# A change to a kernel

A Trainium2 kernel in raw Bass. Each change is traced through the code before it is run; then its result is given, and at the end why.

## The inputs

From the reference program:

~~~python
D_MODEL = 1024
BATCH = 1
SEQ = 128
DEPTH = 2
DEC_BATCH = 1
DEC_SEQ = 128
PAST_LEN = 128
GRID_W = 64
N_LAYERS_A = (DEPTH + 1) // 2
N_LAYERS_B = DEPTH // 2
A_HEADS = 8
A_DQK = 128
A_DV = 256
A_QK = A_HEADS * A_DQK
A_VW = A_HEADS * A_DV
A_IN_COLS = 2 * A_QK + 2 * A_VW + 4 * A_HEADS
A_CONV = 5
A_CHUNK = 64
B_CONV = 31
D_FF = 3584
N_EXPERTS = 8
TOP_K = 2
EPS = 1e-6
POS_THETA = 10000.0
kernel_name = 'hybrid_mlstm_conformer_diffusion_step'
_drawn_inputs = setup_inputs
def setup_inputs(seed: int = 0) -> dict:
    key = jax.random.key(seed)
    ks = jax.random.split(key, 32)
    nrm = lambda k, shape, s: jax.random.normal(k, shape, jnp.float32) * s
    gain = lambda k, shape: 1.0 + nrm(k, shape, 0.02)
    D = D_MODEL
    return {
        'x_prompt': nrm(ks[0], (BATCH, SEQ, D), 1.0),
        'x_sample': nrm(ks[1], (DEC_BATCH, DEC_SEQ, D), 1.0),
        'state_C': nrm(ks[2], (DEC_BATCH, N_LAYERS_A, 2, A_HEADS, A_DQK, A_DV), 0.5),
        'state_n': nrm(ks[3], (DEC_BATCH, N_LAYERS_A, 2, A_HEADS, A_DQK), 0.5),
        'state_m': nrm(ks[4], (DEC_BATCH, N_LAYERS_A, 2, A_HEADS), 1.0),
        'c': nrm(ks[5], (DEC_BATCH, D), 1.0),
        'c_ctx': nrm(ks[6], (D,), 1.0),
        'w_ada': nrm(ks[7], (DEPTH, D, 6 * D), 0.5 * D ** -0.5),
        'b_ada': nrm(ks[8], (DEPTH, 6 * D), 0.02),
        'norm_mix': gain(ks[9], (DEPTH, D)),
        'norm_ffn': gain(ks[10], (DEPTH, D)),
        'a_w_in': nrm(ks[11], (N_LAYERS_A, D, A_IN_COLS), D ** -0.5),
        'a_w_conv': nrm(ks[12], (N_LAYERS_A, A_CONV, 2 * A_QK), A_CONV ** -0.5),
        'a_b_gate': jnp.array([0.0, 3.0, 0.0, 3.0], jnp.float32)[None, :, None]
                    + nrm(ks[13], (N_LAYERS_A, 4, A_HEADS), 0.1),
        'a_gn': gain(ks[14], (N_LAYERS_A, A_VW)),
        'a_w_out': nrm(ks[15], (N_LAYERS_A, A_VW, D), A_VW ** -0.5),
        'b_w_pw1': nrm(ks[16], (N_LAYERS_B, D, 2 * D), D ** -0.5),
        'b_w_dw': nrm(ks[17], (N_LAYERS_B, B_CONV, D), B_CONV ** -0.5),
        'b_b_dw': nrm(ks[18], (N_LAYERS_B, D), 0.02),
        'b_norm': gain(ks[19], (N_LAYERS_B, D)),
        'b_w_pw2': nrm(ks[20], (N_LAYERS_B, D, D), D ** -0.5),
        'ff_w1': nrm(ks[21], (N_LAYERS_A, D, 2 * D_FF), D ** -0.5),
        'ff_w2': nrm(ks[22], (N_LAYERS_A, D_FF, D), D_FF ** -0.5),
        'moe_router': nrm(ks[23], (N_LAYERS_B, D, N_EXPERTS), D ** -0.5),
        'moe_w1': nrm(ks[24], (N_LAYERS_B, N_EXPERTS, D, 2 * D_FF), D ** -0.5),
        'moe_w2': nrm(ks[25], (N_LAYERS_B, N_EXPERTS, D_FF, D), D_FF ** -0.5),
        'norm_out': gain(ks[26], (D,)),
    }
def setup_inputs(seed=0):
    import zlib
    import numpy as np
    out = dict(_drawn_inputs(seed))
    spreads = {}
    factors = {'state_C': 4.525,
     'state_n': 8.0,
     'state_m': 6.698,
     'norm_ffn': 4.118,
     'a_gn': 6.973,
     'b_b_dw': 8.0,
     'b_norm': 6.695,
     'norm_out': 2.791}
    for name, (base, spread) in spreads.items():
        noise = np.random.default_rng([zlib.crc32(name.encode()), seed]).standard_normal(out[name].shape)
        drawn = base * np.exp(spread * noise) if base else spread * noise
        out[name] = __import__('jax').numpy.asarray(drawn.astype(out[name].dtype))
    for name, factor in factors.items():
        out[name] = (out[name] * factor).astype(out[name].dtype)
    return out
~~~

## The kernel

This version passes the check below. Parts that the changes do not touch are left out, as marked.

~~~python
import numpy as np
import concourse.bass as bass
from concourse import mybir
from contextlib import ExitStack
P = 128
D = 1024
KD = D // P
G = 2
T = G * P
HEADS = 8
DV = 256
DVA = DV + 1
# ... lines 13 to 15 left out
EXPERTS = 8
# ... lines 17 to 19 left out
Q_SCALE = float(P) ** -0.5
ROWS = 32 * (DIR - 1) + HEADS
BIG = 1e30
SLOTS = 7
STAGE = 3072
MIX = 2048
ADA_STAGES = 2 * 6 * D // 256
# ... lines 27 to 49 left out
for _q in range(GROUPS):
    EXPERT_ROWS += [("gate", _q, _k, 0) for _k in range(KD)] + [("up", _q, _k, 0) for _k in range(KD)]
    if _q:
        EXPERT_ROWS += [("down", _q - 1, _c, _h) for _c in range(GC) for _h in range(2)]
EXPERT_ROWS += [("down", GROUPS - 1, _c, _h) for _c in range(GC) for _h in range(2)]
# ... lines 55 to 62 stand in the diff
W_BUFS = 4
FF_CUTS = 2 * FC
FRONT = CUT * ROW // P
def behind(row):
    return min(row // CUT + W_BUFS, CUTS)
# ... lines 68 to 80 left out
C_MASK = 2 * P
C_DESC = C_MASK + DIR * P
C_EPS = C_DESC + G * EXPERTS
C_TRI = C_EPS + 1
C_IOTA = C_TRI + P
# ... lines 86 to 92 stand in the diff
    ALU = mybir.AluOpType
    ACT = mybir.ActivationFunctionType
    X = mybir.AxisListType.X
    ctx = ExitStack()
    with ctx:
        def sb(name, *shape):
            return ctx.enter_context(nc.sbuf_tensor(name, list(shape), f32))
        def sem(name):
            return ctx.enter_context(nc.semaphore(name))
        ring = sb("ring", P, SLOTS, STAGE)
        x = sb("x", P, G, D)
        xn = sb("xn", P, G, D)
        hT = sb("hT", P, KD, T)
        gate_b = sb("gate_b", P, G * D)
        so = sb("so", P, 2 * HEADS, T)
# ... lines 108 to 118 left out
        rstd = sb("rstd", P, G)
        lnv = sb("lnv", P, G)
        small = sb("small", P, 16)
        root = sb("root", P, 4, G)
        f32r = mybir.dt.float32r
# ... lines 124 to 129 stand in the diff
            n = int(np.prod(shape))
            a = work[0:rows, at[0]:at[0] + n]
            at[0] += n
            assert at[0] <= WORK
            if len(shape) == 1:
                return a
            names = "abcd"[:len(shape)]
            return a.rearrange(f"p ({' '.join(names)}) -> p {' '.join(names)}",
                               **{k: v for k, v in zip(names, shape)})
        qkT = carve(2 * HEADS, T)
# ... lines 140 to 158 left out
        ca = carve(2, 2, T)
        eq = carve(2, 2, T)
# ... lines 161 to 163 left out
        fe = carve(2, T)
        fd = carve(T)
        pad31 = carve(KD, G, P + B_TAPS - 1)
        cv = carve(KD, T)
        odd = carve(T)
        z = carve(KD, T)
        ez = carve(KD, T)
        sqb = carve(2, T)
        rb = carve(T)
        assert at[0] <= WORK
        at[0] = 0
        work = so[:, :, :].rearrange("p c t -> p (c t)")
        ff_th = carve(2, T)
# ... lines 177 to 195 stand in the diff
        work = hT[:, :, :].rearrange("p k t -> p (k t)")
        gain_out = work[:, 0:D]
        th = carve(ROW)
        sg = carve(ROW)
        hid_tok = carve(ROW)
# ... lines 201 to 209 stand in the diff
        mask = cst[:, C_MASK:C_MASK + DIR * P].rearrange("p (d t) -> p d t", d=DIR)
        desc = cst[:, C_DESC:C_DESC + G * EXPERTS].rearrange("p (g e) -> p g e", g=G)
        eps = cst[:, C_EPS:C_EPS + 1]
        tri = cst[:, C_TRI:C_TRI + P]
        iota = cst[:, C_IOTA:C_IOTA + P]
        htok = xn
        first.close()
        def part(name, *shape):
            return ctx.enter_context(nc.sbuf_tensor(name, list(shape), f32r))
# ... lines 219 to 221 left out
        hid = part("hid", P, 4, ROW)
        hid_hi, hid_lo = hid[:, 0:2, :], hid[:, 2:4, :]
        hT_hi = hg[:, :, :, :].rearrange("p a k t -> p (a k t)").rearrange("p (k t) -> p k t", t=T)
        hT_lo = [hid[:, 2:4, :].rearrange("p a (k t) -> p (a k) t", t=T), part("hT_lo", P, KD // 2, T)[:, :, :]]
# ... lines 226 to 232 stand in the diff
        stage_used = sem("stage_used")
        cond_exp, cond_ready = sem("cond_exp"), sem("cond_ready")
        dve_chain, act_chain = sem("dve_chain"), sem("act_chain")
        x_ready, ss_ready, rstd_ready, hs_squared = sem("x_ready"), sem("ss_ready"), sem("rstd_ready"), sem("hs_squared")
        xn0_ready, xn1_ready, turned = sem("xn0_ready"), sem("xn1_ready"), sem("turned")
        hT0_ready, hT1_ready = sem("hT0_ready"), sem("hT1_ready")
        mod_ready = sem("mod_ready")
        gates_psum, gate_raw, gate_abs, gate_ln = sem("gates_psum"), sem("gate_raw"), sem("gate_abs"), sem("gate_ln")
        gate_M, gate_exps, nat_ready, cols_psum, cols_ready = (sem("gate_M"), sem("gate_exps"), sem("nat_ready"),
                                                               sem("cols_psum"), sem("cols_ready"))
        memsets = sem("memsets")
        proj_out, conv_done, qk_exp, qk_done, so_ready = (sem("proj_out"), sem("conv_done"), sem("qk_exp"),
                                                          sem("qk_done"), sem("so_ready"))
        front, tmp_ready, p_ready, s_ready, kw_ready = (sem("front"), sem("tmp_ready"), sem("p_ready"),
                                                        sem("s_ready"), sem("kw_ready"))
        num_done, qc_used, num_used, hn_ready = sem("num_done"), sem("qc_used"), sem("num_used"), sem("hn_ready")
        c0_in = [sem("c0_in0"), sem("c0_in1")]
        c_stored = [sem("c_stored0"), sem("c_stored1")]
        m_stored, m_ready, y_stored = sem("m_stored"), sem("m_ready"), sem("y_stored")
        hT_back, og_ready = sem("hT_back"), sem("og_ready")
        gateb_psum, gateb_ready = sem("gateb_psum"), sem("gateb_ready")
        u_done, e_done, act_done = sem("u_done"), sem("e_done"), sem("act_done")
        glu_exp, glu_done, cv_ready, sq_ready, ssq_done = (sem("glu_exp"), sem("glu_done"), sem("cv_ready"),
                                                           sem("sq_ready"), sem("ssq_done"))
        rb_ready, z_ready, ez_ready, zs_ready = sem("rb_ready"), sem("z_ready"), sem("ez_ready"), sem("zs_ready")
        route_psum, route_gap, route_exp = sem("route_psum"), sem("route_gap"), sem("route_exp")
# ... lines 259 to 267 stand in the diff
        block = ctx.enter_context(nc.Block())
        def slot(n):
            return n % SLOTS
        def ada_stage(a):
# ... lines 272 to 280 left out
        def _(sp):
            def load(src, base, count, width, first=0):
                def one(n, row, j):
                    sp.wait_ge(stage_used, n - SLOTS + 1)
                    sp.dma_start(ring[:, slot(base + j), 0:width],
                                 src[bass.ds(row, 1), :, :].rearrange("o p n -> (o p) n")
                                 ).then_inc(loaded[slot(base + j)], 16)
                turns = count // SLOTS
                if turns > 1:
                    with sp.Fori(0, turns) as i:
# ... lines 291 to 297 left out
            for n in range(SLOTS):
                if n == 2:
                    sp.dma_start(x[:, :, :], x_in).then_inc(x_in_s, 16)
                    sp.dma_start(gate[:, 1, :], pos).then_inc(pos_in, 16)
                    sp.dma_start(cst[:, :], consts).then_inc(cst_in, 16)
                sp.dma_start(ring[:, n, 0:MIX], mix[n]).then_inc(loaded[n], 16)
# ... lines 304 to 306 left out
            def expert_stage(m, row, j):
                sp.dma_start(ring[:, slot(ST_MOE + j), :], moe[bass.ds(row, 1), :, :].rearrange("o p n -> (o p) n")
                             ).then_inc(loaded[slot(ST_MOE + j)], 16)
# ... lines 310 to 312 left out
            with sp.Fori(1, (EXPERTS - 1) * FC // SLOTS) as i:
# ... lines 314 to 316 left out
            sp.wait_ge(plan_ready, 1)
            items = sp.value_load(plan[0:1, 7:8], min_val=1, max_val=1 + OVER)
            with sp.Fori(0, items) as k:
                e = sp.value_load(plan[0:1, bass.ds(k + 1, 1)], min_val=0, max_val=EXPERTS - 1)
                with sp.Fori(0, FC // SLOTS) as i:
                    for j in range(SLOTS):
                        sp.wait_ge(split_ready, k * CUTS + i * (2 * SLOTS)
                                   + (FF_CUTS + (EXPERTS - 1) * CUTS + 2 * (j - SLOTS + 1)))
# ... lines 325 to 342 stand in the diff
            def link(ins):
                n_chain[0] += 1
                ins.then_inc(act_chain, 1)
                act.wait_ge(act_chain, n_chain[0])
# ... lines 347 to 356 left out
            def norm_turn(q):
                square_sum(q)
                act.activation(xn[:, 0, :], x[:, 0, :], ACT.Copy, scale=rstd[:, 0:1]).then_inc(xn0_ready, 1)
# ... lines 360 to 367 left out
            def gate_copies(q):
                for i in range(4):
# ... lines 370 to 372 left out
                    act.activation(gate[:, i // 2, (i % 2) * 512:(i % 2 + 1) * 512], ps[:, i, :],
                                   ACT.Copy).then_inc(gateb_ready, 1)
# ... lines 375 to 378 left out
            for w in range(2):
                act.activation(rt[:, w, :, :], ps[0:ROWS, MISC, w * T:(w + 1) * T], ACT.Identity,
# ... lines 381 to 393 left out
            for s in range(N_IN):
                b = UB + s % 2
                act.wait_ge(stage_used, ST_IN + s + 1)
                if s < HEADS:
# ... lines 398 to 402 left out
                    act.activation(pad[:, s % 2, 1, :, 2:P + 2], ps[:, b, T:2 * T].rearrange("p (g t) -> p g t", g=G),
                                   ACT.Copy).then_inc(proj_out, 1)
                elif s < 2 * HEADS:
                    act.activation(vaug[:, :, s - HEADS, 0:DV], ps[:, b, :].rearrange("p (g v) -> p g v", g=G),
                                   ACT.Copy).then_inc(proj_out, 1)
# ... lines 408 to 424 left out
            for it in range(ITS):
# ... lines 426 to 429 left out
                if g == 0:
                    if h >= 2:
                        act.wait_ge(c_stored[h % 2], 16 * (h // 2))
                    act.activation(stc[:, h % 2, :, :], ps[:, QB:QB + 2, 0:DVA], ACT.Copy).then_inc(qc_used, 1)
# ... lines 434 to 448 left out
            def ff_high(c, j):
                n = ST_FF + c
                act.wait_ge(loaded[slot(n)], 16 * (n // SLOTS + 1))
# ... lines 452 to 456 left out
                act.activation(w_hi[:, (2 * c + j) % W_BUFS, :], ring[:, slot(n), j * CUT * ROW:(j + 1) * CUT * ROW],
                               ACT.Copy).then_inc(hi_ready, 1)
# ... lines 459 to 464 left out
            for b in range(2):
                ks = slice(4 * b, 4 * b + 4)
                act.wait_ge(hT0_ready, 8 + 4 * b + 4)
                act.wait_ge(hT1_ready, 8 + 4 * b + 4)
                act.activation(hT_hi[:, ks, :], hT[:, ks, :], ACT.Copy).then_inc(hT_hi_ready, 1)
            gate_copies(1)
            for c in range(FC):
                for j in range(2):
                    if c + 1 < FC:
                        ff_high(c + 1, j)
                    if j == 0:
                        act.wait_ge(u_done, c + 1)
                        act.activation(ff_th[:, c % 2, :], ps[:, UB + c % 2, 0:T], ACT.Tanh, scale=0.5
# ... lines 478 to 480 left out
            for s in range(N_PW1):
                act.wait_ge(stage_used, pw1_stage(s) + 1)
                act.activation(fe[:, s % 2, :], ps[:, UB + s % 2, T:2 * T], ACT.Tanh, scale=0.5).then_inc(glu_exp, 1)
# ... lines 484 to 492 left out
            link(act.activation(rb, ps[:, YB, 0:T], ACT.Ln, scale=1.0 / D, bias=eps))
# ... lines 494 to 500 left out
            act.activation(tk[:, 3, :], tk[:, 2, :], ACT.Exp).then_inc(route_exp, 1)
            for b in range(2):
                act.wait_ge(htok_psum, b + 1)
                act.activation(htok[:, 0, b * 512:(b + 1) * 512], ps[:, YB + b, :], ACT.Copy).then_inc(htok_ready0, 1)
            def hg_high(i):
                act.wait_ge(gathered, i + 1)
                act.activation(hg_hi, ps[:, UB:UB + 2, :].rearrange("p b (k t) -> p (b k) t", k=4), ACT.Copy
                               ).then_inc(hg_hi_ready, 1)
            def last_output(i):
# ... lines 510 to 515 stand in the diff
            with act.Fori(0, items) as i:
# ... lines 517 to 526 stand in the diff
                            act.activation(th, ps[:, 2 * (q % 2), :], ACT.Tanh, scale=0.5).then_inc(e_done, 1)
                        if s == behind(TURN_ROW[q]):
                            act.wait_ge(hid_turned, i * GROUPS + (q + 1))
                            act.activation(hid_hi[:, q % 2, :], ps[:, 6, :], ACT.Copy).then_inc(hid_hi_ready, 1)
                    if s == behind(GATHER_ROW):
                        hg_high(i + 1)
                    if s < CUTS:
                        sl = slot(ST_MOE + s // 2)
                        if s % 2 == 0:
                            act.wait_ge(loaded[sl], i * (16 * FC // SLOTS) + 16 * ((ST_MOE + s // 2) // SLOTS + 1))
                        act.wait_ge(stage_used, i * CUTS + (ST_MOE + s - W_BUFS + 1))
                        act.activation(w_hi[:, s % W_BUFS, :], ring[:, sl, s % 2 * CUT * ROW:(s % 2 + 1) * CUT * ROW],
                                       ACT.Copy).then_inc(hi_ready, 1)
            last_output(items)
            act.wait_ge(act_done, items * GROUPS + FC)
            act.dma_start(gain_out, norm_out).then_inc(no_in, 16)
            square_sum(4)
            act.activation(xn[:, 0, :], x[:, 0, :], ACT.Copy, scale=rstd[:, 0:1]).then_inc(xn0_ready, 1)
# ... lines 545 to 553 left out
        def _(dve):
            n_chain = [0]
            def link(ins):
                n_chain[0] = n_chain[0] + 1
                ins.then_inc(dve_chain, 1)
                dve.wait_ge(dve_chain, n_chain[0])
            STT, TT, TS = dve.scalar_tensor_tensor, dve.tensor_tensor, dve.tensor_scalar
            def rsqrt(out, total, n, width, last=None):
                v, y, t = (root[:, i, 0:width] for i in range(3))
                bits = mybir.dt.int32
                link(TS(v, total, 1.0 / n, EPS, ALU.mult, ALU.add))
                link(TS(t.bitcast(bits), v.bitcast(bits), 1, None, ALU.logical_shift_right))
                link(TS(y.bitcast(bits), t.bitcast(bits), -1.0, float(0x5F3759DF), ALU.mult, ALU.add))
                for step in range(3):
                    link(TT(t, y, y, ALU.mult))
                    link(STT(t, t, -0.5, v, ALU.mult, ALU.mult))
                    end = STT(out if step == 2 else y, t, 1.5, y, ALU.add, ALU.mult)
# ... lines 571 to 576 left out
            TT(silu_c[:, :], vec[:, V_COND:V_COND + KD * G], ce[:, :], ALU.mult).then_inc(cond_ready, 1)
            dve.wait_ge(x_in_s, 16)
            dve.wait_ge(pos_in, 16)
            TT(x[:, 1, :], x[:, 1, :], gate[:, 1, :], ALU.add).then_inc(x_ready, 1)
            def modulation(hv):
# ... lines 582 to 594 left out
                else:
                    TT(mod[:, v, ks, :], src, bias, ALU.add).then_inc(mod_ready, 1)
            def square_sum(q):
# ... lines 598 to 600 left out
                rsqrt(rstd[:, :], ss[:, :], D, G).then_inc(rstd_ready, 1)
                dve.wait_ge(rstd_ready, q + 1)
            def norm(q):
                dve.wait_ge(x_ready, q + 1)
                square_sum(q)
                TS(xn[:, 1, :], x[:, 1, :], rstd[:, 1:2], None, ALU.mult).then_inc(xn1_ready, 1)
            def norm_turn(q):
                if q > 0:
                    norm(q)
                for b in range(2):
# ... lines 611 to 613 left out
                    for i in range(4):
                        k = 4 * b + i
                        TS(hT[:, k, P:T], ps[:, YB + 2 + b, i * P:(i + 1) * P], scl[:, q, k, 1:2], mod[:, 3 * q, k, 1:2],
# ... lines 617 to 625 left out
            STT(rt[:, 4, :, :], rt[:, 3, :, :], -1.0, rt[:, 3, :, :], ALU.mult, ALU.min).then_inc(gate_abs, 1)
            dve.wait_ge(gate_ln, 1)
            link(STT(rt[:, 7, :, :], rt[:, 3, :, :], 0.0, rt[:, 6, :, :], ALU.min, ALU.subtract))
# ... lines 629 to 631 left out
            link(TT(row[:, 0:2, :], rt[:, 2, :, :], rt[:, 3, :, :], ALU.subtract))
            link(dve.tensor_tensor_scan(row[:, 6, :], one, row[:, 0, :], 0.0, ALU.mult, ALU.max))
            link(dve.tensor_tensor_scan(row[:, 7, :], one, row[:, 1, :], rc[:, 2:3], ALU.mult, ALU.max))
            link(TS(small[0:ROWS, 0:1], row[:, 6, P - 1:P], -1.0, None, ALU.mult))
            TT(rt[:, 4, :, :], rt[:, 3, :, :], row[:, 6:8, :], ALU.add).then_inc(gate_M, 1)
# ... lines 637 to 641 left out
            def conv_qk(s):
# ... lines 643 to 645 left out
                for t in range(A_TAPS):
                    for j in range(2):
# ... lines 648 to 650 left out
                        ins = (TS(out, src, w, None, ALU.mult) if t == 0 else STT(out, src, w, out, ALU.mult, ALU.add))
                    if t < A_TAPS - 1:
                        link(ins)
                ins.then_inc(conv_done, 1)
            def silu_qk(s):
# ... lines 656 to 661 stand in the diff
                    silu_qk(s - 1)
            silu_qk(HEADS - 1)
            dve.wait_ge(cols_psum, 1)
            gate_cols = ps[:, MISC, 0:6 * ROWS].rearrange("p (q r) -> p q r", q=6)
            dve.tensor_copy(col, gate_cols)
            link(TS(kscale, gate_cols[:, 4:6, :], 0.5, None, ALU.mult))
            TS(kscale[:, 0, :], kscale[:, 0, :], Q_SCALE, None, ALU.mult).then_inc(cols_ready, 1)
            for s in range(2 * HEADS, N_IN):
                i = 2 * (s - 2 * HEADS)
                dve.wait_ge(proj_out, s + 1)
                TS(so[:, i:i + 2, :], so[:, i:i + 2, :], 1.0, 0.5, ALU.add, ALU.mult).then_inc(so_ready, 1)
            def masked(it):
                dve.wait_ge(front, it + 1)
                TT(tmp[:, it % 2, :, :], ps[:, UB + it % 2, P:3 * P].rearrange("p (d t) -> p d t", d=DIR), mask,
                   ALU.add).then_inc(tmp_ready, 1)
            def out_gate(it):
                h, g = it // 2, it % 2
                dve.wait_ge(hT_back, it + 1)
                for c in range(2):
                    f = 2 * h + c
                    o = so[:, f, g * P:(g + 1) * P]
                    ins = STT(o, ps[:, UB + it % 2, c * P:(c + 1) * P], vec[:, V_GN + f:V_GN + f + 1], o,
# ... lines 684 to 688 left out
            for it in range(ITS):
                h, g = it // 2, it % 2
                b = UB + it % 2
# ... lines 692 to 696 left out
                for d in range(DIR):
                    ins = STT(sT[:, it % 2, d, :], pe_[:, it % 2, d, :], 0.25 * Q_SCALE, ps[:, b, 0:P], ALU.mult,
# ... lines 699 to 731 left out
                STT(hs, src[:, 1, 0:DV], small[:, 15:16], h0, ALU.mult, ALU.add).then_inc(num_used, 1)
# ... lines 733 to 736 left out
                TS(hn, hs, small[:, 6:7], None, ALU.mult).then_inc(hn_ready, 1)
# ... lines 738 to 741 left out
            def residual(q, last_stage, scale=1.0):
# ... lines 743 to 748 left out
                TT(x[:, :, :], x[:, :, :], gate, ALU.add).then_inc(x_ready, 1)
            def ff_low(c, j):
                n = 2 * c + j
                dve.wait_ge(hi_ready, n + 1)
                TT(w_lo[:, n % W_BUFS, :], ring[:, slot(ST_FF + c), j * CUT * ROW:(j + 1) * CUT * ROW],
                   w_hi[:, n % W_BUFS, :].bitcast(f32), ALU.subtract).then_inc(split_ready, 1)
# ... lines 755 to 758 left out
            for b in range(2):
                ks = slice(4 * b, 4 * b + 4)
                dve.wait_ge(hT_hi_ready, b + 1)
                TT(hT_lo[b], hT[:, ks, :], hT_hi[:, ks, :].bitcast(f32), ALU.subtract).then_inc(hT_lo_ready, 1)
# ... lines 763 to 777 left out
            for s in range(N_PW1):
# ... lines 779 to 786 left out
                for t in range(B_TAPS):
# ... lines 788 to 791 left out
                    elif t == 1:
                        ins = TS(to, src, w, None, ALU.mult)
                    else:
                        dve.wait_ge(dve_chain, begun + t - 1)
                        ins = STT(to, src, w, to, ALU.mult, ALU.add)
                    ins.then_inc(dve_chain, 1)
                n_chain[0] = begun + B_TAPS
                dve.wait_ge(dve_chain, n_chain[0])
                TT(out, out, even_odd[1], ALU.add).then_inc(cv_ready, 1)
# ... lines 801 to 804 left out
            for k in range(KD + 2):
                if k < KD:
                    STT(z[:, k, :], cv[:, k, :], vec[:, V_BNORM + k:V_BNORM + k + 1], rb, ALU.mult, ALU.mult
                        ).then_inc(z_ready, 1)
                if k >= 2:
                    dve.wait_ge(ez_ready, k - 1)
                    STT(z[:, k - 2, :], ez[:, k - 2, :], 1.0, z[:, k - 2, :], ALU.add, ALU.mult
# ... lines 812 to 814 left out
            def bc(a):
                return a.unsqueeze(2).to_broadcast([P, G, EXPERTS])
            dve.wait_ge(route_psum, 1)
            link(dve.tensor_copy(lg, ps[:, MISC, 0:G * EXPERTS].rearrange("p (g e) -> p g e", g=G)))
            cur = lg
            for j in range(2):
                link(dve.tensor_reduce(tk[:, j, :], cur, X, ALU.max))
                link(TT(key, cur, bc(tk[:, j, :]), ALU.is_equal))
                link(TT(key, key, desc, ALU.mult))
                link(dve.tensor_reduce(tk[:, 4 + j, :], key, X, ALU.max))
                link(TT(oh[:, j, :, :], desc, bc(tk[:, 4 + j, :]), ALU.is_equal))
                if j == 0:
                    link(STT(l2, oh[:, 0, :, :], -3e38, lg, ALU.mult, ALU.add))
                    cur = l2
            TT(sel, oh[:, 0, :, :], oh[:, 1, :, :], ALU.add).then_inc(sel_ready, 1)
            TT(tk[:, 2, :], tk[:, 1, :], tk[:, 0, :], ALU.subtract).then_inc(route_gap, 1)
            for b in range(2):
                dve.wait_ge(htok_psum, b + 3)
                dve.tensor_copy(htok[:, 1, b * 512:(b + 1) * 512], ps[:, YB + 2 + b, :]).then_inc(htok_ready1, 1)
            dve.wait_ge(route_exp, 1)
# ... lines 835 to 877 stand in the diff
            link(TS(plan_f[:, 0:1], rank[:, EXPERTS - 1:EXPERTS], float(EXPERTS), None, ALU.add))
            link(TS(plan_f[:, 7:8], rank[:, EXPERTS - 1:EXPERTS], 1.0, None, ALU.add))
            dve.tensor_copy(plan[0:1, :], plan_f[0:1, :]).then_inc(plan_ready, 1)
            def hg_low(i):
# ... lines 882 to 905 stand in the diff
                            dve.wait_ge(e_done, i * GROUPS + (FC + q + 1))
                            n_chain[0] = i * GROUPS + (start + q)
                            link(STT(sg, th, 1.0, ps[:, b, :], ALU.add, ALU.mult))
                            STT(hid_tok, sg, 0.5, ps[:, b + 1, :], ALU.mult, ALU.mult).then_inc(act_done, 1)
                        if s == behind(TURN_ROW[q]):
                            dve.wait_ge(hid_hi_ready, i * GROUPS + (q + 1))
                            TT(hid_lo[:, q % 2, :], ps[:, 6, :], hid_hi[:, q % 2, :].bitcast(f32), ALU.subtract
                               ).then_inc(hid_ready, 1)
                    if s == behind(GATHER_ROW):
                        hg_low(i + 1)
                    if s < CUTS:
                        dve.wait_ge(hi_ready, i * CUTS + (FF_CUTS + s + 1))
# ... lines 918 to 940 stand in the diff
            no = gain_out
            STT(xn[:, 1, :], x[:, 1, :], rstd[:, 1:2], no, ALU.mult, ALU.mult).then_inc(fin_ready, 1)
            dve.wait_ge(xn0_ready, 5)
            TT(xn[:, 0, :], xn[:, 0, :], no, ALU.mult).then_inc(fin_ready, 1)
        @block.tensor
        def _(pe):
            def arrived(n, j=None):
                j = n if j is None else j
                sl = slot(j)
                turn = n // SLOTS if isinstance(n, int) else None
                assert turn is not None
                pe.wait_ge(loaded[sl], 16 * (turn + 1))
                return ring[:, sl, :]
            def ada(a, n):
# ... lines 955 to 960 left out
                for j in range(2):
                    c = (2 * (a % 2) + j) * P
                    for k in range(KD):
                        ins = pe.matmul(ps[:, MODB + hv % 2, c:c + P], w[:, k * 256 + j * P:k * 256 + (j + 1) * P],
                                        silu_c[:, k * G:(k + 1) * G].unsqueeze(2).to_broadcast([P, G, P // G]), start=(k == 0), stop=(k == KD - 1))
                ins.then_inc(stage_used, 1)
            def norm_turn(q):
                for g in range(G):
                    pe.wait_ge([xn0_ready, xn1_ready][g], q + 1)
                    for b in range(2):
                        for i in range(4):
                            k = 4 * b + i
                            ins = pe.transpose(ps[:, YB + 2 * g + b, i * P:(i + 1) * P], xn[:, g, k * P:(k + 1) * P],
                                               ident)
# ... lines 975 to 1130 left out
            def square_sum(s):
                pe.wait_ge(sq_ready, s + 1)
                pe.matmul(ps[:, YB, 0:T], ones, sqb[:, s % 2, :], start=(s == 0), stop=(s == N_PW1 - 1)
                          ).then_inc(ssq_done, 1)
            for s in range(N_PW1):
# ... lines 1136 to 1138 left out
                for j in range(2):
                    for k in range(KD):
                        ins = pe.matmul(ps[:, UB + s % 2, j * T:(j + 1) * T], w[:, (j * KD + k) * P:(j * KD + k + 1) * P],
# ... lines 1142 to 1154 left out
            for g in range(G):
                for k in range(KD):
                    ins = pe.matmul(ps[:, MISC, g * EXPERTS:(g + 1) * EXPERTS], tokens(hT, k, g), wr[:, k, :],
# ... lines 1158 to 1160 left out
            for g in range(G):
                for b in range(2):
                    for i in range(4):
                        ins = pe.transpose(ps[:, YB + 2 * g + b, i * P:(i + 1) * P], tokens(hT, 4 * b + i, g), ident)
                    ins.then_inc(htok_psum, 1)
            pe.wait_ge(sel_ready, 1)
            for g in range(G):
                pe.matmul(ps[:, MISC, g * EXPERTS:(g + 1) * EXPERTS], tri, sel[:, g, :], start=True, stop=(g == 0))
                if g == 1:
                    pe.matmul(ps[:, MISC, g * EXPERTS:(g + 1) * EXPERTS], ones, sel[:, 0, :], start=False, stop=True)
            for g in range(G):
                ins = pe.matmul(ps[:, MISC, G * EXPERTS:(G + 1) * EXPERTS], ones, sel[:, g, :], start=(g == 0),
# ... lines 1173 to 1196 stand in the diff
            with pe.Fori(0, items) as i:
                pe.wait_ge(hg_ready, i + 1)
                for r, (kind, q, k, half) in enumerate(EXPERT_ROWS):
                    s = r // CUT
# ... lines 1201 to 1203 left out
                    if kind == "down":
                        if (k, half) == (0, 0):
                            pe.wait_ge(hid_ready, i * GROUPS + (q + 1))
                            if q == 0:
                                pe.wait_ge(y_ready, i + 1)
                        c = slice(k * P, (k + 1) * P)
# ... lines 1210 to 1216 left out
                    if r in UP_END:
                        ins.then_inc(u_done, 1)
                    if r in TURN_ROW:
                        t = TURN_ROW.index(r)
                        pe.wait_ge(act_done, i * GROUPS + (FC + t + 1))
# ... lines 1222 to 1242 stand in the diff
    cst = np.zeros((P, C_ALL), np.float32)
    cst[:, C_ID:C_ID + P] = np.eye(P)
    cst[:, C_ONE:C_ONE + P] = 1.0
    j, t = np.arange(P)[:, None], np.arange(P)[None, :]
    cst[:, C_MASK:C_MASK + P] = np.where(j <= t, 0.0, BIG)
# ... lines 1248 to 1255 left out
    quarter = D // 4
    freqs = (np.float32(10000.0) ** (-np.arange(quarter, dtype=np.float32) / quarter)).astype(np.float32)
    ar, ac = r[:, None] * freqs, c[:, None] * freqs
    pos = np.zeros((P, D), np.float32)
    pos[:, :] = np.concatenate([np.sin(ar), np.cos(ar), np.sin(ac), np.cos(ac)], axis=-1)
    return cst, pos
def kernel(**inputs):
    import concourse.bacc as bacc
    from concourse.bass_utils import run_bass_kernel_spmd
    a = {k: np.asarray(v) for k, v in inputs.items()}
    def chunks(v):
        return v.reshape(-1, P).T
    cond = np.stack([a["c_ctx"], a["c"][0]], axis=0).reshape(G, KD, P).transpose(2, 1, 0).reshape(P, KD * G)
    vecs = np.concatenate([chunks(a["b_ada"]), chunks(a["norm_mix"]), chunks(a["norm_ffn"]), chunks(a["a_gn"]),
                           chunks(a["b_b_dw"]), chunks(a["b_norm"]), chunks(a["a_w_conv"]), chunks(a["b_w_dw"]),
                           cond], axis=1)
    consts, pos = _constants()
    rowc = np.zeros((ROWS, 4), np.float32)
    w_gate = np.zeros((P, KD, 2, ROWS), np.float32)
# ... lines 1275 to 1281 left out
    def columns(w, width):
        n = w.shape[1] // width
# ... lines 1284 to 1322 left out
~~~

## The check

Each version is built for the chip and then run in the instruction-level simulator with its race detector on. The run must end, and the outputs must be finite and agree with the reference within bounds. A version can fail by a data race, a semaphore race, a deadlock, NaN or inf, wrong values, a read of memory that it has not written, or a refusal by the build. The simulator fills memory that was never written with NaN and refuses most reads of bytes that still belong to an earlier tile. The race detector takes semaphore waits and drains, with what follows from them, as order. Queue order serves between TensorE's matmuls and transposes, except in the row-tile case below; on another engine it does not order a compute instruction's write after an earlier compute instruction's read, whatever the distance. It also counts as data races, when nothing orders them, two engines on one PSUM bank and 32-partition quadrant, reads included; two matmuls from different row tiles of one tiling mode into one bank and quadrant; and two Pool instructions in which different Q7 cores both read or both write the same 16 partitions, the cores being counted from each operand's start partition. A wait on an engine's compute instruction covers its earlier compute instructions. Most reads of SBUF or PSUM bytes last written under another tensor's name are refused, padding included.

## Change 1, to the kernel above

~~~diff
--- before.py
+++ after.py
@@ -55,8 +55,7 @@
 assert len(EXPERT_ROWS) == FC * PER
 UP_END = [EXPERT_ROWS.index(("up", _q, KD - 1, 0)) for _q in range(GROUPS)]
 TURN_ROW = [UP_END[_q] + (8 if _q < GROUPS - 1 else 5) for _q in range(GROUPS)]
-SCATTER_ROWS = [40, 46, 52, 58]
-BACK_ROW = 66
+STORED_CUT = 20
 GATHER_ROW = 156
 CUT = 3
 CUTS = len(EXPERT_ROWS) // CUT
@@ -86,7 +85,7 @@
 C_ALL = C_IOTA + P
 OVER = (2 * G * P - 1) // (P + 1)
 ITEMS = EXPERTS + OVER
-COLS = ITEMS + 1
+ZEROED = ITEMS + 1 + OVER
 def mlstm_conformer_kernel(nc, vecs, consts, rowc, x_in, pos, w_gate, w_router, mix, ff, moe, c0, norm_out,
                            y_out, c_out, m_out):
     f32 = mybir.dt.float32
@@ -124,6 +123,9 @@
         first = ExitStack()
         plan_f = sb("plan_f", P, 8)
         plan = ctx.enter_context(nc.sbuf_tensor("plan", [1, 8], mybir.dt.int32))
+        dest = ctx.enter_context(nc.sbuf_tensor("dest", [P, 2 * 2 * G], mybir.dt.uint32))
+        xg = nc.dram_tensor("xg", [(ITEMS + 1) * P, D], f32)
+        yg = nc.dram_tensor("yg", [(ITEMS + 1) * P, D], f32)
         work = first.enter_context(nc.sbuf_tensor("work", [P, WORK], f32))
         at = [0]
         def carve(*shape, rows=P):
@@ -177,19 +179,18 @@
         ff_sg = carve(2, T)
         fact = carve(2, T)
         at[0] = 0
-        acc = carve(G, D)
+        xi = carve(D)
         y_sb = carve(D)
-        pick = carve(G, P)
-        pick_w = carve(G, P)
-        back = carve(G, P)
         lg = carve(G, EXPERTS)
         l2 = carve(G, EXPERTS)
         oh = carve(2, G, EXPERTS)
         key = carve(G, EXPERTS)
         tk = carve(9, G)
         sel = carve(G, EXPERTS)
-        item_pos = carve(G, COLS)
-        item_comb = carve(G, COLS)
+        place = carve(G, EXPERTS)
+        spill = carve(G, EXPERTS)
+        chosen = carve(2, G, EXPERTS)
+        at_row = carve(2, G)
         over = carve(4, EXPERTS)
         assert at[0] <= 2 * HEADS * T
         at[0] = 0
@@ -201,9 +202,9 @@
         more = OVER + 1
         hit = carve(more, EXPERTS)
         hit_desc = carve(more, EXPERTS)
-        prod = carve(G, more, EXPERTS)
-        prod_comb = carve(G, more, EXPERTS)
-        has, who, first_slots = carve(more), carve(more), carve(G, more)
+        has, who = carve(more), carve(more)
+        zeros = qkT[:, 0:D // T, :].rearrange("p c t -> p (c t)")
+        picked = ring[:, 0:2, 0:G * D].rearrange("p j (g n) -> p j g n", g=G)
         gate = gate_b[:, 0:G * D].rearrange("p (g d) -> p g d", g=G)
         ident = cst[:, C_ID:C_ID + P]
         ones = cst[:, C_ONE:C_ONE + P]
@@ -226,7 +227,6 @@
         ff_hi, ff_lo = (hid[:, _n, :].rearrange("p (c t) -> p c t", t=T) for _n in range(2))
         ps = ctx.enter_context(nc.psum_tensor("ps", [P, 8, 512], f32))
         MODB, MISC, UB, YB, QB = 0, 1, 2, 4, 6
-        LAST_BANKS = 0, 1, 7, 6
         vec_in, cst_in, x_in_s, pos_in, late_in = sem("vec_in"), sem("cst_in"), sem("x_in_s"), sem("pos_in"), sem("late_in")
         no_in = sem("no_in")
         loaded = [sem(f"loaded{i}") for i in range(SLOTS)]
@@ -259,9 +259,11 @@
         fin_ready = sem("fin_ready")
         sel_ready, pos_psum, plan_ready = sem("sel_ready"), sem("pos_psum"), sem("plan_ready")
         htok_psum, htok_ready0, htok_ready1 = sem("htok_psum"), sem("htok_ready0"), sem("htok_ready1")
-        pick_ready, gathered, picks_used = sem("pick_ready"), sem("gathered"), sem("picks_used")
-        hg_hi_ready, hg_ready, back_ready = sem("hg_hi_ready"), sem("hg_ready"), sem("back_ready")
-        y_ready, scattered, acc_added = sem("y_ready"), sem("scattered"), sem("acc_added")
+        gathered, hg_hi_ready, hg_ready, y_ready = sem("gathered"), sem("hg_hi_ready"), sem("hg_ready"), sem("y_ready")
+        zeros_ready, xg_zeroed, dest_ready, xg_stored = (sem("zeros_ready"), sem("xg_zeroed"), sem("dest_ready"),
+                                                         sem("xg_stored"))
+        all_stored = sem("all_stored")
+        xi_in, yg_stored, picked_in = sem("xi_in"), sem("yg_stored"), [sem("picked_in0"), sem("picked_in1")]
         hi_ready, split_ready, front_used = sem("hi_ready"), sem("split_ready"), sem("front_used")
         hT_hi_ready, hT_lo_ready = sem("hT_hi_ready"), sem("hT_lo_ready")
         hid_turned, hid_hi_ready, hid_ready = sem("hid_turned"), sem("hid_hi_ready"), sem("hid_ready")
@@ -325,18 +327,49 @@
                         expert_stage(None, e * FC + i * SLOTS + j, j)
         @block.gpsimd
         def _(pool):
+            pool.memset(lnv[:, :], 0.0)
+            pool.memset(zeros, 0.0).then_inc(zeros_ready, 1)
             pool.memset(vaug[:, :, :, DV:DVA], 1.0).then_inc(memsets, 1)
             pool.wait_ge(x_ready, 1)
             pool.memset(pad[:, :, :, :, 0:2], 0.0).then_inc(memsets, 1)
             pool.memset(pad[:, :, :, :, P + 2:P + 4], 0.0).then_inc(memsets, 1)
+            pool.wait_ge(zeros_ready, 1)
+            pool.wait_ge(loaded[0], 16)
+            for i in range(ITEMS + 1):
+                pool.dma_start(xg[i * P:(i + 1) * P, :], zeros).then_inc(xg_zeroed, 16)
+            for i in range(EXPERTS + 1, ITEMS + 1):
+                pool.dma_start(yg[i * P:(i + 1) * P, :], zeros).then_inc(xg_zeroed, 16)
             for h in range(HEADS):
                 if h >= 2:
                     pool.wait_ge(num_done, 2 * (h - 2) + 2)
                 pool.dma_start(c0b[:, h % 2, :, :], c0[h]).then_inc(c0_in[h % 2], 16)
             pool.wait_ge(x_ready, 3)
             pool.memset(pad31, 0.0).then_inc(memsets, 1)
-            pool.memset(acc, 0.0).then_inc(acc_added, 1)
-            pool.memset(back, 0.0).then_inc(back_ready, 1)
+            pool.wait_ge(xg_zeroed, 16 * ZEROED)
+            pool.wait_ge(htok_ready0, 2)
+            pool.wait_ge(htok_ready1, 2)
+            pool.wait_ge(dest_ready, 1)
+            for j in range(2):
+                for g in range(G):
+                    n = j * G + g
+                    pool.indirect_dma_start(xg[:, :], bass.IndirectOffsetOnAxis(ap=dest[:, n:n + 1], axis=0),
+                                            htok[:, g, :], None).then_inc(xg_stored, 16)
+            pool.wait_ge(xg_stored, 64)
+            pool.dma_start(xi, xg[0:P, :]).then_inc(xi_in, 16)
+            pool.wait_ge(plan_ready, 1)
+            items = pool.value_load(plan[0:1, 0:1], min_val=EXPERTS, max_val=ITEMS)
+            with pool.Fori(0, items) as i:
+                pool.wait_ge(gathered, i + 1)
+                pool.dma_start(xi, xg[bass.ds((i + 1) * P, P), :]).then_inc(xi_in, 16)
+            pool.wait_ge(yg_stored, items * 16 + 16)
+            pool.tensor_tensor(lnv[:, :], lnv[:, :], lnv[:, :], ALU.add).then_inc(all_stored, 1)
+            pool.wait_ge(all_stored, 1)
+            for g in range(G):
+                for j in range(2):
+                    n = 2 * G + j * G + g
+                    pool.indirect_dma_start(picked[:, j, g, :], None, yg[:, :],
+                                            bass.IndirectOffsetOnAxis(ap=dest[:, n:n + 1], axis=0)
+                                            ).then_inc(picked_in[g], 16)
         @block.scalar
         def _(act):
             n_chain = [0]
@@ -510,6 +543,8 @@
                 act.wait_ge(stage_used, i * CUTS + ST_MOE)
                 act.activation(y_sb.rearrange("p (b n) -> p b n", b=2), ps[:, YB:YB + 2, :], ACT.Copy
                                ).then_inc(y_ready, 1)
+                act.wait_ge(y_ready, i + 1)
+                act.dma_start(yg[bass.ds(i * P, P), :], y_sb).then_inc(yg_stored, 16)
             hg_high(0)
             act.wait_ge(plan_ready, 1)
             items = act.value_load(plan[0:1, 0:1], min_val=EXPERTS, max_val=ITEMS)
@@ -517,10 +552,8 @@
                 for s in range(CUTS + 1):
                     if s == W_BUFS:
                         last_output(i)
-                    if s == behind(BACK_ROW):
-                        act.wait_ge(picks_used, i + 1)
-                        act.activation(back, ps[:, 7, 0:T].rearrange("p (g t) -> p g t", g=G), ACT.Copy
-                                       ).then_inc(back_ready, 1)
+                    if s == STORED_CUT:
+                        act.wait_ge(yg_stored, i * 16 + 16)
                     for q in range(GROUPS):
                         if s == behind(UP_END[q]):
                             act.wait_ge(u_done, i * GROUPS + (FC + q + 1))
@@ -656,6 +689,7 @@
                 dve.wait_ge(qk_exp, s + 1)
                 STT(qkT[:, 2 * s:2 * s + 2, :], eq[:, s % 2, :, :], 1.0, ca[:, s % 2, :, :], ALU.add, ALU.mult
                     ).then_inc(qk_done, 1)
+            dve.wait_ge(xg_zeroed, 16 * ZEROED)
             for s in range(HEADS):
                 conv_qk(s)
                 if s >= 1:
@@ -835,43 +869,28 @@
             link(TS(tk[:, 6, :], tk[:, 3, :], 1.0, None, ALU.add))
             link(dve.reciprocal(tk[:, 7, :], tk[:, 6, :]))
             link(TT(tk[:, 8, :], tk[:, 7, :], tk[:, 3, :], ALU.mult))
-            link(TT(oh[:, 0, :, :], oh[:, 0, :, :], bc(tk[:, 7, :]), ALU.mult))
-            link(TT(oh[:, 1, :, :], oh[:, 1, :, :], bc(tk[:, 8, :]), ALU.mult))
-            own = item_comb[:, :, 0:EXPERTS]
-            link(TT(own, oh[:, 0, :, :], oh[:, 1, :, :], ALU.add))
             dve.wait_ge(pos_psum, 1)
-            slots = item_pos[:, :, 0:EXPERTS]
-            link(TT(key, ps[:, MISC, 0:G * EXPERTS].rearrange("p (g e) -> p g e", g=G), sel, ALU.mult))
-            link(STT(slots, sel, -1.0, key, ALU.add, ALU.add))
-            def make_picks(i):
-                for g in range(G):
-                    p = item_pos[:, g, bass.ds(i, 1)] if not isinstance(i, int) else item_pos[:, g, i:i + 1]
-                    w = item_comb[:, g, bass.ds(i, 1)] if not isinstance(i, int) else item_comb[:, g, i:i + 1]
-                    TS(pick[:, g, :], iota, p, None, ALU.is_equal)
-                    ins = TS(pick_w[:, g, :], iota, p, w, ALU.is_equal, ALU.mult)
-                ins.then_inc(pick_ready, 1)
-            make_picks(0)
             count, is_over, rank, order = (over[:, n, :] for n in range(4))
             link(dve.tensor_copy(count, ps[:, MISC, G * EXPERTS:(G + 1) * EXPERTS]))
             link(TS(is_over, count, float(P), None, ALU.is_gt))
             link(dve.tensor_tensor_scan(rank, cst[:, C_ONE:C_ONE + EXPERTS], is_over, 0.0, ALU.mult, ALU.add))
             link(TT(order, is_over, rank, ALU.mult))
-            over_items = slice(EXPERTS, COLS)
-            def each(a):
-                return a.unsqueeze(1).to_broadcast([P, G] + list(a.shape[1:]))
+            pos = ps[:, MISC, 0:G * EXPERTS].rearrange("p (g e) -> p g e", g=G)
+            link(STT(spill, order.unsqueeze(1).to_broadcast([P, G, EXPERTS]), -2.0, desc, ALU.add, ALU.add))
+            link(STT(spill, pos, float(P), spill, ALU.is_ge, ALU.mult))
+            link(TT(spill, spill, desc, ALU.subtract))
+            link(STT(place, spill, float(P), pos, ALU.mult, ALU.add))
+            link(TT(chosen, oh, place.unsqueeze(1).to_broadcast([P, 2, G, EXPERTS]), ALU.mult))
+            link(dve.tensor_reduce(at_row, chosen, X, ALU.add))
+            for n in range(2):
+                ins = TS(dest[:, n * 2 * G:(n + 1) * 2 * G], at_row.rearrange("p j g -> p (j g)"),
+                         float((EXPERTS + n) * P), None, ALU.add)
+            ins.then_inc(dest_ready, 1)
             link(TT(hit, order.unsqueeze(1).to_broadcast([P, more, EXPERTS]),
                     iota[:, 1:1 + more].unsqueeze(2).to_broadcast([P, more, EXPERTS]), ALU.is_equal))
-            TT(hit_desc, hit, desc[:, 0, :].unsqueeze(1).to_broadcast([P, more, EXPERTS]), ALU.mult)
-            for g in range(G):
-                of_group = [a[:, g, :].unsqueeze(1).to_broadcast([P, more, EXPERTS]) for a in (slots, own)]
-                STT(prod[:, g, :, :], of_group[0], -float(P), hit, ALU.add, ALU.mult)
-                ins = TT(prod_comb[:, g, :, :], of_group[1], hit, ALU.mult)
-            link(ins)
+            link(TT(hit_desc, hit, desc[:, 0, :].unsqueeze(1).to_broadcast([P, more, EXPERTS]), ALU.mult))
             dve.tensor_reduce(has, hit, X, ALU.add)
-            dve.tensor_reduce(who, hit_desc, X, ALU.add)
-            dve.tensor_reduce(first_slots, prod, X, ALU.add)
-            link(dve.tensor_reduce(item_comb[:, :, over_items], prod_comb, X, ALU.add))
-            STT(item_pos[:, :, over_items], first_slots, -1.0, each(has), ALU.add, ALU.add)
+            link(dve.tensor_reduce(who, hit_desc, X, ALU.add))
             STT(plan_f[:, 2:2 + OVER], has[:, 0:OVER], float(EXPERTS), who[:, 0:OVER], ALU.mult, ALU.subtract)
             dve.memset(plan_f[:, 1:2], float(EXPERTS - 1))
             dve.memset(plan_f[:, 5:7], 0.0)
@@ -882,24 +901,12 @@
                 dve.wait_ge(hg_hi_ready, i + 1)
                 TT(hg_lo, ps[:, UB:UB + 2, :].rearrange("p b (k t) -> p (b k) t", k=4),
                    hg_hi.bitcast(f32), ALU.subtract).then_inc(hg_ready, 1)
-            def add_output(i, n):
-                dve.wait_ge(scattered, i * 4 + (n + 1))
-                dve.wait_ge(acc_added, i * 4 + (n + 1))
-                a = acc[:, n // 2, (n % 2) * 512:(n % 2 + 1) * 512]
-                TT(a, ps[:, 7, :], a, ALU.add).then_inc(acc_added, 1)
             hg_low(0)
             dve.wait_ge(plan_ready, 1)
             items = dve.value_load(plan[0:1, 0:1], min_val=EXPERTS, max_val=ITEMS)
             start = n_chain[0]
             with dve.Fori(0, items) as i:
                 for s in range(CUTS + 1):
-                    for n in range(4):
-                        if s == behind(SCATTER_ROWS[n]):
-                            add_output(i, n)
-                    if s == behind(BACK_ROW) + 1:
-                        dve.wait_ge(picks_used, i + 1)
-                        dve.wait_ge(gathered, i + 1)
-                        make_picks(i + 1)
                     for q in range(GROUPS):
                         b = 2 * (q % 2)
                         if s == behind(UP_END[q]):
@@ -918,23 +925,14 @@
                         TT(w_lo[:, s % W_BUFS, :], ring[:, slot(ST_MOE + s // 2), s % 2 * CUT * ROW:(s % 2 + 1) * CUT * ROW],
                            w_hi[:, s % W_BUFS, :].bitcast(f32), ALU.subtract).then_inc(split_ready, 1)
             n_chain[0] = items * GROUPS + start
-            dve.wait_ge(acc_added, items * 4 + 1)
             dve.wait_ge(gateb_ready, 16)
-            link(TT(acc, acc, gate, ALU.mult))
-            link(TT(x[:, :, :], x[:, :, :], acc, ALU.add))
-            for n in range(5):
-                if n < 4:
-                    part_n = n // 2, slice((n % 2) * 512, (n % 2 + 1) * 512)
-                    dve.wait_ge(scattered, items * 4 + (n + 1))
-                    TT(acc[:, part_n[0], part_n[1]], ps[:, LAST_BANKS[n], :], gate[:, part_n[0], part_n[1]], ALU.mult
-                       ).then_inc(dve_chain, 1)
-                if n > 0:
-                    dve.wait_ge(dve_chain, n_chain[0] + n)
-                    ins = TT(x[:, before[0], before[1]], x[:, before[0], before[1]], acc[:, before[0], before[1]],
-                             ALU.add)
-                before = part_n
+            for g in range(G):
+                dve.wait_ge(picked_in[g], 32)
+                link(TS(picked[:, 0, g, :], picked[:, 0, g, :], tk[:, 7, g:g + 1], None, ALU.mult))
+                link(STT(picked[:, 1, g, :], picked[:, 1, g, :], tk[:, 8, g:g + 1], picked[:, 0, g, :], ALU.mult, ALU.add))
+                link(TT(picked[:, 0, g, :], picked[:, 1, g, :], gate[:, g, :], ALU.mult))
+                ins = TT(x[:, g, :], x[:, g, :], picked[:, 0, g, :], ALU.add)
             ins.then_inc(x_ready, 1)
-            n_chain[0] = n_chain[0] + 4
             dve.wait_ge(no_in, 16)
             dve.wait_ge(x_ready, 5)
             square_sum(4)
@@ -1173,24 +1171,13 @@
                                 stop=(g == G - 1))
             ins.then_inc(pos_psum, 1)
             def gather(i):
-                pe.wait_ge(pick_ready, i + 1)
+                pe.wait_ge(xi_in, i * 16 + 16)
                 for k in range(KD):
-                    for g in range(G):
-                        ins = pe.matmul(ps[:, UB + k // 4, (k % 4) * P:(k % 4 + 1) * P], htok[:, g, k * P:(k + 1) * P],
-                                        pick[:, g, :], start=(g == 0), stop=(g == G - 1))
+                    ins = pe.transpose(ps[:, UB + k // 4, (k % 4) * P:(k % 4 + 1) * P], xi[:, k * P:(k + 1) * P], ident)
                 ins.then_inc(gathered, 1)
-            def scatter(i, n):
-                if n == 0:
-                    pe.wait_ge(y_ready, i + 1)
-                    pe.wait_ge(back_ready, i + 1)
-                pe.wait_ge(acc_added, i * 4 + (n + 1))
-                pe.matmul(ps[:, 7, :], back[:, n // 2, :], y_sb[:, (n % 2) * 512:(n % 2 + 1) * 512],
-                          start=True, stop=True).then_inc(scattered, 1)
             def product(out, hi, lo, w, start, stop):
                 w = (slice(None), w[0], slice(w[1], w[1] + ROW))
                 return three(out, hi, lo, w_hi[w], w_lo[w], start, stop)
-            pe.wait_ge(htok_ready0, 2)
-            pe.wait_ge(htok_ready1, 2)
             gather(0)
             pe.wait_ge(plan_ready, 1)
             items = pe.value_load(plan[0:1, 0:1], min_val=EXPERTS, max_val=ITEMS)
@@ -1222,21 +1209,8 @@
                         for c in range(GC):
                             ins = pe.transpose(ps[:, 6, c * P:(c + 1) * P], hid_tok[:, c * P:(c + 1) * P], ident)
                         ins.then_inc(hid_turned, 1)
-                    if r in SCATTER_ROWS:
-                        scatter(i, SCATTER_ROWS.index(r))
-                    if r == BACK_ROW:
-                        pe.wait_ge(acc_added, i * 4 + 5)
-                        for g in range(G):
-                            ins = pe.transpose(ps[:, 7, g * P:(g + 1) * P], pick_w[:, g, :], ident)
-                        ins.then_inc(picks_used, 1)
                     if r == GATHER_ROW:
                         gather(i + 1)
-            pe.wait_ge(acc_added, items * 4 + 1)
-            pe.wait_ge(y_ready, items + 1)
-            pe.wait_ge(back_ready, items + 1)
-            for n in range(4):
-                pe.matmul(ps[:, LAST_BANKS[n], :], back[:, n // 2, :], y_sb[:, (n % 2) * 512:(n % 2 + 1) * 512],
-                          start=True, stop=True).then_inc(scattered, 1)
 _INPUTS = ("vecs", "consts", "rowc", "x_in", "pos", "w_gate", "w_router", "mix", "ff", "moe", "c0", "norm_out")
 _OUTPUTS = (("y_out", (P, G, D)), ("c_out", (HEADS, P, DIR, DVA)), ("m_out", (ROWS, 1)))
 def _constants():
~~~

### Trace

1. Hunks in order.
 - Constants: the scatter and back rows go. `STORED_CUT = 20` and `ZEROED = ITEMS + 1 + OVER` arrive.
 - New SBUF `dest` (uint32, [128, 8]), and DRAM `xg` and `yg`, (ITEMS+1)*128 rows each.
 - The carve in `so` loses `acc`, the picks and `item_*`, and gains `xi`, `place`, `spill`, `chosen`, `at_row`. `zeros` is a view of `qkT`, `picked` a view of `ring`.
 - Semaphores are swapped.
 - Pool: zero fill, indirect scatters, `xi` loads in a loop, indirect gathers.
 - Scalar: `y_sb` is stored to `yg`, and the `back` copy goes.
 - Vector: a wait before `conv_qk`, new destination arithmetic, a new final combination; picks and `add_output` go.
 - Tensor: `gather` becomes transposes of `xi`; scatters into bank 7 go.

2. Counts. OVER = 511 // 129 = 3, ITEMS = 11. Zero DMAs: 12 to `xg`, blocks 9 to 11 of `yg` make 3, total 15 = ZEROED. Pool and Vector both wait for 240, the full sum, so no partial completion can satisfy them.

3. Is a destination row right? The plan takes `has*8 - who` as the expert, so desc[e] = 8-e. `STT(spill, order, -2.0, desc, ADD, ADD)` gives order-2+desc. It is multiplied by (pos>=128), then desc is subtracted. For pos=5, e=3: spill=-5, place=-640+5=-635, and +1024 gives 389 = 3*128+5. For pos=130 with order=1: spill=-1, place=-128+130=2, row 1026 = block 8, slot 2. That is the first overflow item. With order=3, block 10 results. At most 256 tokens reach an expert, so one overflow block is enough. The position is zero-based, since the old code formed `sel - 1 + pos*sel`. All rows are distinct and non-negative, so uint32 holds them.

4. Are the new Vector operands legal? `pos` and the source of the copy into `count` lie in PSUM, but each instruction takes only one PSUM tensor. `chosen` has the free shape 2,2,8, three dimensions, within the 3-D patterns the Trainium skill's DVE operand page gives for tensor_tensor. `oh` is no longer scaled, so it stays one-hot. Each dependent step is linked. The two `dest` writes are disjoint, and the second's increment covers the first. `has` is covered by the link on `who`.

5. Space in `so`: xi 0-1023, y_sb 1024-2047, and the small arrays add 16+16+32+16+18+16+16+16+32+4+32 = 214. The end is 2262, below 4096. `tk` at 2128 is outside both large buffers and survives until the end.

6. Zero fill. `zeros` is 4*256 = 1024 floats. The memset increments `zeros_ready`, and Pool waits before the DMAs. Vector's new wait for 240 precedes every write to `qkT`. Left-out carves might alias it, and those lines are not shown. `lnv` has no printed user besides Pool, and the wait on `zeros_ready` also covers its memset before the later add.

7. Scatters. Pool waits `xg_zeroed` in full, both `htok_ready` at 2, and `dest_ready`. Source is `htok[:, g, :]`, 1024 wide, matching `xg` rows. Within one DMA each token has another row, so indices are unique, as the DMA page requires. Could the four unordered DMAs collide? Choices j=0 and j=1 are different experts and slots are counted over both groups, so actual rows never meet. Whether the detector uses actual rows or the whole `xg[:, :]` is not shown; this stays a risk. The wait for 64 is the full sum before the first `xi` load.

8. The `xi` loop. First load raises `xi_in` to 16; PE `gather(0)` waits 16 and raises `gathered` to 1. Pool trip 0 waits 1, loads block 1, reaching 32; PE `gather(1)` waits 1*16... that expression with i=1 is 32, correct. Middle trip i=4 loads block 5 after gathered=5. On the last trip with items=11, Pool loads block 11, the twelfth, within the tensor and zeroed; PE's last gather consumes it. No cycle exists: `gather(i+1)` at row 156 needs a load dependent only on the previous gather.

9. PSUM banks. `gather(0)` writes banks 2 and 3 after `xi_in`, which implies `dest_ready` and both `htok_ready`, hence earlier Vector reads have ended, including those of MISC. At row 156 the last user of banks 2,3 was q=5, whose `act_done` PE awaited at row 135. Group 6 uses 0 and 1. Bank 6 is rewritten at row 156 after `hid_ready` of group 5 was awaited at row 152. Bank 7 is no longer touched there.

10. Removed waits. `th` and `hid_tok` were not guarded by `acc_added`: PE awaits `act_done` before each turn, and Scalar awaits `hid_turned` before its next `th`. YB is still guarded by `y_ready` before the first down row.

11. Stores of `y_sb`. `last_output(0)` at s=4 copies the old YB banks and stores block 0, which no destination addresses. At s=20 Scalar waits 16. Trip 1 writes `y_sb` only afterwards and stores item 0's output in block 1. After the loop `last_output(items)` stores block items. The `n=1` half of `dest` adds another 128 rows, matching this shift. Pool waits items*16+16, exactly items+1 stores. Zero blocks of `yg` were complete before `xi` was loaded, so Scalar's stores follow them. Blocks 0 to 8 are always stored since items>=8.

12. Does gathering into `ring` slots 0 and 1 race with weights? The final `yg` store follows `stage_used` at items*CUTS+ST_MOE, so PE has finished, hence also `split_ready`, `hi_ready` and `loaded` for every cut. SP loads the items' stages, which Scalar awaits. The 2048 columns fit in 3072.

13. Final combination. `picked_in[g]` receives two DMAs, and Vector waits 32, the complete sum. `tk[7]` weights choice 0, `tk[8]` choice 1. In-place and rewritten parts are linked. The last TT of group 0 touches a different half from group 1. `x_ready` rises once, to 5. The chain count stays `items*GROUPS + start`, since the removed links were outside that count or before `start`.

14. The register slices: `bass.ds((i + 1) * P, P)` ends at most at row 1536, as does `bass.ds(i * P, P)` with items=11. The Pool add has both operands in SBUF and is legal.

15. Weighing. No certain fault was met. The riskiest access is the gather into `ring`, closed by `pool.wait_ge(yg_stored, items * 16 + 16)` and the `stage_used` wait behind it. The remaining doubts are how unordered indirect scatters are judged and unseen aliases of `qkT` or `lnv`. The forecast is a pass, with a data race as the main alternative.

Verdict before the run: it passes the check (chance of passing: 77 in 100).

### Result

The version passed the check. It also gave the right result on a Trainium2 chip.

## Why change 1 passed

A near version failed with a semaphore race:

~~~text
SemaphoreRace: DVE (I-4249) waits for semaphore $195 picked_in >= 32, which can be met by Pool (I-613) (incremented it to 16), Pool (I-616) (incremented it to 32) and also by Pool (I-619) (incremented it to 48), Pool (I-622) (incremented it to 64): on hardware the wait may pass after either.
~~~

From that version to this one (the hunks that bear on the fault; 6 others are left out):

~~~diff
--- before.py
+++ after.py
@@ -262,5 +263,6 @@
         zeros_ready, xg_zeroed, dest_ready, xg_stored = (sem("zeros_ready"), sem("xg_zeroed"), sem("dest_ready"),
                                                          sem("xg_stored"))
-        xi_in, yg_stored, picked_in = sem("xi_in"), sem("yg_stored"), sem("picked_in")
+        all_stored = sem("all_stored")
+        xi_in, yg_stored, picked_in = sem("xi_in"), sem("yg_stored"), [sem("picked_in0"), sem("picked_in1")]
         hi_ready, split_ready, front_used = sem("hi_ready"), sem("split_ready"), sem("front_used")
         hT_hi_ready, hT_lo_ready = sem("hT_hi_ready"), sem("hT_lo_ready")
@@ -363,5 +370,5 @@
                     pool.indirect_dma_start(picked[:, j, g, :], None, yg[:, :],
                                             bass.IndirectOffsetOnAxis(ap=dest[:, n:n + 1], axis=0)
-                                            ).then_inc(picked_in, 16)
+                                            ).then_inc(picked_in[g], 16)
         @block.scalar
         def _(act):
@@ -921,5 +928,5 @@
             dve.wait_ge(gateb_ready, 16)
             for g in range(G):
-                dve.wait_ge(picked_in, 32 * (g + 1))
+                dve.wait_ge(picked_in[g], 32)
                 link(TS(picked[:, 0, g, :], picked[:, 0, g, :], tk[:, 7, g:g + 1], None, ALU.mult))
                 link(STT(picked[:, 1, g, :], picked[:, 1, g, :], tk[:, 8, g:g + 1], picked[:, 0, g, :], ALU.mult, ALU.add))
~~~

The place most easily broken is the return of the gathered expert rows. Pool issues four indirect DMAs into `picked`, two per group, and nothing between them waits. Each now ends in `.then_inc(picked_in[g], 16)`, and Vector waits `dve.wait_ge(picked_in[g], 32)`. Two DMAs of 16 make 32, the whole sum of that semaphore, so the wait cannot pass before both rows of group g have landed.

The near version used one `picked_in` for all four and waited `32 * (g + 1)`. The message lists Pool increments to 16, 32, 48 and 64 against the wait for 32. The later two DMAs, for group 1, can supply counts while a group 0 gather is still writing. The Trainium skill's DMA page gives the same rule: up to 16 engines finish independently, issue order is not completion order, and a wait for part of the sum of DMAs in flight together on one semaphore can pass before the earlier ones have landed. So the rule comes from both the message and a skill page. On a chip the near version could read stale rows in group 0; that was not run. Its wait for 64 was a full sum, and only the first was open.

The gathers may overwrite `ring` because `pool.wait_ge(yg_stored, items * 16 + 16)` follows the final store, which itself follows the last `stage_used`.

The trace in hindsight. The forecast was right. Step 13 decided it: "`picked_in[g]` receives two DMAs, and Vector waits 32, the complete sum". Recounted: the 15 zero fills give 240, the carve ends at 2262, destination rows 389 and 1026 hold, and items + 1 stores match Pool's wait. Step 8 wrote "1*16" and corrected it to 32 within the step. Step 6 left aliases of `qkT` and `lnv` on unprinted lines, and step 7 left open how unordered indirect scatters are judged. The pass shows that the checker reports neither in this kernel. The distinct rows argued in step 3 are what make the scatters sound.

To carry over. Where a kernel issues several DMAs without waits between them and consumes them in groups, check that each wait asks for the full sum of every increment on its semaphore that is ordered neither after the wait nor after the increments it counts; a partial sum of those needs a semaphore per group, or a wait between the groups.
